# A change to a kernel

A Trainium2 kernel in Tile. Each change is traced through the code before it is run; then its result is given, and at the end why.

## The inputs

From the reference program:

~~~python
D_MODEL = 1024
BATCH = 1
SEQ = 1024
DEPTH = 2
CHUNK = 64
N_META = 16
EPS = 1e-6
GLA_HEADS = 4
GLA_DV = D_MODEL // 2 // GLA_HEADS
GLA_DK = GLA_DV // 2
GLA_LOWRANK = 16
GLA_TAU = 16.0
FOX_DH = 64
FOX_HEADS = D_MODEL // 2 // FOX_DH
Q_BLOCK = 128
FORGET_BIAS_INIT = 4.0
D_FF = 128 * (-(-8 * D_MODEL // (3 * 128)))
CONV_W = 3
GLA_WIDTH = GLA_HEADS * GLA_DV
FOX_WIDTH = FOX_HEADS * FOX_DH
MIX_WIDTH = GLA_WIDTH + FOX_WIDTH
IN_SIZES = (GLA_HEADS * GLA_DK, GLA_HEADS * GLA_DK, GLA_WIDTH, GLA_WIDTH, GLA_LOWRANK,
            FOX_WIDTH, FOX_WIDTH, FOX_WIDTH, FOX_HEADS)
N_IN = sum(IN_SIZES)
kernel_name = "hymba_style_gla_fox_convffn_streaming"
_drawn_inputs = setup_inputs
def setup_inputs(seed: int = 0) -> dict:
    key = jax.random.key(seed)
    ks = jax.random.split(key, 16)
    def nrm(k, shape, scale):
        return jax.random.normal(k, shape, jnp.float32) * scale
    return {
        'x': nrm(ks[0], (BATCH, SEQ, D_MODEL), 1.0),
        'meta_tokens': nrm(ks[1], (N_META, D_MODEL), 1.0),
        'attn_norm': 1.0 + nrm(ks[2], (DEPTH, D_MODEL), 0.02),
        'w_in': nrm(ks[3], (DEPTH, D_MODEL, N_IN), D_MODEL ** -0.5),
        'w_alpha_up': nrm(ks[4], (DEPTH, GLA_LOWRANK, GLA_HEADS * GLA_DK), GLA_LOWRANK ** -0.5),
        'b_alpha': nrm(ks[5], (DEPTH, GLA_HEADS * GLA_DK), 0.1),
        'b_forget': FORGET_BIAS_INIT + nrm(ks[6], (DEPTH, FOX_HEADS), 0.5),
        'gla_norm': 1.0 + nrm(ks[7], (DEPTH, GLA_WIDTH), 0.02),
        'fox_norm': 1.0 + nrm(ks[8], (DEPTH, FOX_WIDTH), 0.02),
        'w_out': nrm(ks[9], (DEPTH, MIX_WIDTH, D_MODEL), MIX_WIDTH ** -0.5),
        'ffn_norm': 1.0 + nrm(ks[10], (DEPTH, D_MODEL), 0.02),
        'w_up': nrm(ks[11], (DEPTH, D_MODEL, 2 * D_FF), D_MODEL ** -0.5),
        'conv_w': nrm(ks[12], (DEPTH, CONV_W, 2 * D_FF), CONV_W ** -0.5),
        'conv_b': nrm(ks[13], (DEPTH, 2 * D_FF), 0.02),
        'w_down': nrm(ks[14], (DEPTH, D_FF, D_MODEL), D_FF ** -0.5),
        'final_norm': 1.0 + nrm(ks[15], (D_MODEL,), 0.02),
    }
def setup_inputs(seed=0):
    import zlib
    import numpy as np
    out = dict(_drawn_inputs(seed))
    spreads = {}
    factors = {'gla_norm': 5.837,
     'fox_norm': 3.224,
     'ffn_norm': 3.241,
     'conv_b': 3.03,
     'final_norm': 2.872}
    for name, (base, spread) in spreads.items():
        noise = np.random.default_rng([zlib.crc32(name.encode()), seed]).standard_normal(out[name].shape)
        drawn = base * np.exp(spread * noise) if base else spread * noise
        out[name] = __import__('jax').numpy.asarray(drawn.astype(out[name].dtype))
    for name, factor in factors.items():
        out[name] = (out[name] * factor).astype(out[name].dtype)
    return out
~~~

## The kernel

This version passes the check below. Parts that the changes do not touch are left out, as marked.

~~~python
from contextlib import ExitStack
import numpy as np
import concourse.bass as bass
import concourse.tile as tile
from concourse import mybir
from concourse._compat import with_exitstack
from concourse.masks import make_identity
F32 = mybir.dt.float32
F32R = mybir.dt.float32r
BF16 = mybir.dt.bfloat16
AF = mybir.ActivationFunctionType
ALU = mybir.AluOpType
AX = mybir.AxisListType
PSUM = bass.MemoryType.PSUM
DRAM = bass.MemoryType.DRAM
D = 1024
SEQ = 1024
DEPTH = 2
META = 16
T = META + SEQ
KD = D // 128
NFF = 22
EPS = 1e-6
BIG = 3.0e38
CH = [(0, 400), (400, 384), (784, 256)]
CH_LAST = [(14, 386), (400, 384), (784, 256)]
# ... lines 27 to 32 stand in the diff
V_AN, V_FN, V_BA, V_CW, V_CB, V_GN, V_XN, V_BF = 0, 8, 16, 18, 150, 194, 198, 202
NV = 203
V_FIN = DEPTH * NV
FGROUPS = [(0, 4), (4, 4), (8, 4), (12, 4), (16, 3), (19, 3)]
NSPLIT = 4
# ... lines 38 to 43 stand in the diff
        return ids
    def drop(self, ids):
# ... lines 46 to 52 stand in the diff
        return Slot(t, id)
    def put(self, *slots):
        for s in slots:
            self.free.append(s.id)
class Slot:
    def __init__(self, t, id):
        self.t, self.id = t, id
    def __getitem__(self, i):
        return self.t[i]
class PsumTags:
    def __init__(self, tags):
        self.tags = tags
    def tile(self, shape, dtype, tag, name):
        pool, bufs = self.tags[tag]
        return pool.tile(shape, dtype, tag=tag, name=name, bufs=bufs)
class Work:
    def __init__(self):
        self.q, self.left, self.boxes, self.debt = [], 0.0, [], 0.0
    def after(self, box):
        i = self.boxes.index(box) + 1
        return self.boxes[i] if i < len(self.boxes) else None
    def add(self, gen, cost):
        self.q.append(gen)
        self.left += cost
    def run(self, us):
        us += self.debt
        while us > 0 and self.q:
            try:
                c = next(self.q[0])
# ... lines 82 to 91 left out
class Kern:
    def __init__(self, ctx, tc, hT0, wm, wd, vec, wau, out):
        self.tc, self.nc, self.ctx = tc, tc.nc, ctx
        self.hT0, self.wm, self.wd, self.wau_d, self.out = hT0, wm, wd, wau, out
        nc = self.nc
        nc.scalar.preload_act_table_set("natural_log_exp_and_others")
        c = ctx.enter_context(tc.tile_pool(name="consts", bufs=1))
        self.vec = c.tile([128, V_FIN + 8], F32, name="vec")
        nc.scalar.dma_start(self.vec[:], vec)
        self.ident = c.tile([128, 128], F32, name="ident")
        make_identity(nc, self.ident[:])
# ... lines 103 to 108 left out
        self.wp = ctx.enter_context(tc.tile_pool(name="w", bufs=3))
        self.slots = Slots()
        self.slots.add(ctx.enter_context(tc.tile_pool(name="slots", bufs=1)), NSLOT, "s")
        dp = ctx.enter_context(tc.tile_pool(name="dr", bufs=1, space=DRAM))
        self.hd = [dp.tile([128, T], F32, name=f"hd{k}") for k in range(KD)]
        self.mixd = [dp.tile([128, T], F32, name=f"mixd{k}") for k in range(KD)]
        self.ogd = [dp.tile([128, T], F32, name=f"ogd{k}") for k in range(4)]
        self.cd = dp.tile([8, T], F32, name="cd")
        self.later = []
        self.att = False
    def v(self, lyr, off, i=0, rows=slice(None)):
        o = lyr * NV + off + i
        return self.vec[rows, o:o + 1]
    def weights(self, src, slots=None):
        nc = self.nc
        nk = src.shape[1]
        parts = []
        if slots:
            HI, LO = slots
        for k0 in range(0, nk, 4):
            n = min(4, nk - k0)
            raw = self.wp.tile([128, 4, 128], F32, tag="raw", name="raw", bufs=4)
            nc.sync.dma_start(raw[:, :n, :], src[:, k0:k0 + n, :])
            if slots:
                hi, lo = HI[:, k0:k0 + 4, :], LO[:, k0:k0 + 4, :]
            else:
                hi = self.wp.tile([128, 4, 128], F32R, tag="hi", name="hi")
                lo = self.wp.tile([128, 4, 128], F32R, tag="lo", name="lo")
            nc.scalar.copy(hi[:, :n, :], raw[:, :n, :])
            eng = nc.gpsimd if self.att else nc.vector
            eng.tensor_tensor(out=lo[:, :n, :], in0=raw[:, :n, :], in1=hi[:, :n, :].bitcast(F32), op=ALU.subtract)
            for k in range(n):
                parts.append((hi[:, k, :], lo[:, k, :]))
        return parts
    def narrow_weights(self, src):
        nc = self.nc
        parts = []
        for k0 in range(0, src.shape[1], 4):
            raw = self.wp.tile([128, 4, 128], F32, tag="raw", name="raw", bufs=4)
            nc.sync.dma_start(raw[:], src[:, k0:k0 + 4, :])
            both = self.wp.tile([128, 4, 128], F32R, tag="hi", name="both")
            nc.scalar.copy(both[:, :, 0:64], raw[:, :, 0:64])
            nc.vector.tensor_tensor(out=both[:, :, 64:128], in0=raw[:, :, 0:64],
                                    in1=both[:, :, 0:64].bitcast(F32), op=ALU.subtract)
            parts += [both[:, k, :] for k in range(4)]
        return parts
    def stream(self, tiles):
        ahead = None
        for i, (src, f) in enumerate(tiles):
            w = ahead if ahead is not None else self.weights(src)
# ... lines 159 to 167 left out
        todo, self.later = self.later, []
        for f in todo:
            f()
    def unit(self, pp, box, src, ks, xs, c0, n, evac, before=None):
# ... lines 172 to 189 left out
    def add_tile(self, work, pp, src, xs, chunks, evac, ks=range(KD), w=None, before=None):
        box = {"src": src, "work": work}
        if w is not None:
            box["w"] = w
        work.boxes.append(box)
        for j, (c0, n) in enumerate(chunks):
            work.add(self.unit(pp, box, src, ks, xs, c0, n, evac, (before or {}).get(j)), len(ks) * 3 * mm_us(n))
# ... lines 197 to 203 left out
        for (c0, n), ps in zip(chunks, pss):
# ... lines 205 to 220 left out
    def norm_feed(self, nm, k, h, c0, n, add=None):
# ... lines 222 to 230 left out
    def norm_square(self, nm, h, c0, n, add=None):
        nc = self.nc
        first = c0 not in nm["fed"]
# ... lines 234 to 237 left out
        else:
            sq = nm["tp"].tile([128, 400], F32, tag="sq", name="sq", bufs=2)
            nc.scalar.activation(sq[:, :n], h, AF.Square)
            (add or nc.gpsimd).tensor_tensor(out=acc, in0=acc, in1=sq[:, :n], op=ALU.add)
    def norm_scale(self, nm, pp, c0, n, tag="mm"):
        nc = self.nc
        r = nm["r"][:, c0:c0 + n]
        if c0 not in nm["done"]:
            nm["done"].add(c0)
            ps = pp.tile([128, 512], F32, tag=tag, name="ssq")
            nc.tensor.matmul(ps[:, :n], self.ones[:], r, start=True, stop=True)
            tp = nm["tp"]
            vv = tp.tile([128, 400], F32, tag="vv", name="vv", bufs=1)
            y0 = tp.tile([128, 400], F32, tag="y0", name="y0", bufs=1)
            a = tp.tile([128, 400], F32, tag="ra", name="ra", bufs=1)
            nc.vector.tensor_scalar(out=vv[:, :n], in0=ps[:, :n], scalar1=1.0 / D, scalar2=EPS,
                                    op0=ALU.mult, op1=ALU.add)
            self.rsqrt(r, vv[:, :n], y0[:, :n], a[:, :n], nm.pop("pin", False))
        return r
    def split(self, hi, lo, src, scale=None):
        nc = self.nc
        if scale is None:
            nc.scalar.copy(hi, src)
            nc.vector.tensor_tensor(out=lo, in0=src, in1=hi.bitcast(F32), op=ALU.subtract)
        else:
            nc.scalar.mul(hi, src, scale)
            nc.vector.scalar_tensor_tensor(out=lo, in0=src, scalar=scale, in1=hi.bitcast(F32),
                                           op0=ALU.mult, op1=ALU.subtract)
# ... lines 266 to 272 left out
    def head(self, tiles, pp, nm, feed):
        s = self.slots
        held, w, waiting = [], [], []
# ... lines 276 to 280 left out
        for j, (c0, n) in enumerate(CH):
            for t, (src, evac) in enumerate(tiles):
# ... lines 283 to 312 left out
                waiting.append((evac, ps, c0, n))
# ... lines 314 to 320 left out
    def gla_products(self, lyr, p, gp, pp, nm, g):
        nc = self.nc
        s = self.slots
        rs = lambda c0, n: self.norm_scale(nm, pp, c0, n)
# ... lines 325 to 335 left out
        def ev_v(hh):
            def ev(ps, c0, n):
                vt = gp.tile([128, 400], F32, tag="vt", name="vt", bufs=3)
# ... lines 339 to 343 left out
    def gv_store(self, gv, gvm, hh):
        nc = self.nc
        def st(t0, nt, src, meta):
# ... lines 347 to 350 left out
        return st
    def to_natural(self, pp, src, c0, n, store):
        nc = self.nc
        t0, t1 = CTILES[[c for c, _ in CH].index(c0)]
        tr = pp.tile([128, 4, 128], F32, tag="tr", name="tr")
        off, meta = 0, t0 == 0
        if meta:
            nc.tensor.transpose(tr[0:META, 3, :], src[:, 0:META], self.ident[:])
            off, t0 = META, 1
        for j in range(t1 - t0):
            nc.tensor.transpose(tr[:, j, :], src[:, off + 128 * j:off + 128 * j + 128], self.ident[:])
        store(t0, t1 - t0, tr[:, :t1 - t0, :], False)
        if meta:
            store(0, 1, tr[0:META, 3, :], True)
    def gla_decay(self, lyr, p, gp, pp, g):
        nc = self.nc
        rem, gk = g["rem"], g["gk"]
        A = gp.tile([128, T], F32, tag="A", name="A")
        B = gp.tile([128, T], F32, tag="B", name="B")
        for c0, n in CH:
            z = pp.tile([128, 512], F32, tag="S", name="z")
# ... lines 372 to 375 left out
        nc.vector.tensor_tensor_scan(out=A[:], data0=self.reset[:], data1=B[:], initial=0.0,
                                     op0=ALU.mult, op1=ALU.add)
        Ar = A[:, META:T].rearrange("p (c t) -> p c t", t=64)
        Br = B[:, META:T].rearrange("p (c t) -> p c t", t=64)
        nc.vector.tensor_tensor(out=Br, in0=Ar[:, :, 63:64].to_broadcast([128, 16, 64]), in1=Ar,
                                op=ALU.subtract)
        nc.vector.tensor_tensor(out=B[:, 0:META], in0=A[:, META - 1:META].to_broadcast([128, META]),
                                in1=A[:, 0:META], op=ALU.subtract)
# ... lines 384 to 386 left out
        nc.vector.tensor_tensor(out=gk[:, :T], in0=gk[:, :T], in1=B[:], op=ALU.mult)
    def gla_steps(self, lyr, p, gp, pp, g, fill):
        nc = self.nc
        gk, gq, gv, gvm, dec = g["gk"], g["gq"], g["gv"], g["gvm"], g["dec"]
        S = None
        tail = []
        for (c0, n), (t0, t1) in zip([(0, META), (META, 384)] + CH[1:], [(0, 1), (1, 4)] + CTILES[1:]):
            nt = t1 - t0
            rows = META if t0 == 0 else 128
            kd = gp.tile([128, 3, 128], F32, tag="kd", name="kd", bufs=2)
            tr = pp.tile([128, 4, 128], F32, tag="tr", name="tr")
            for j in range(nt):
                nc.tensor.transpose(tr[:rows, j, :], gk[:, c0 + 128 * j:c0 + 128 * j + rows], self.ident[:])
            nc.vector.tensor_copy(kd[:rows, :nt, :], tr[:rows, :nt, :])
            fill(0.5)
            chunks = [(0, 0, META, None)] if t0 == 0 else \
                [(j, 64 * b, 64 * b + 64, 2 * (t0 - 1 + j) + b) for j in range(nt) for b in range(2)]
            o = [pp.tile([128, 4, 128], F32, tag=("av", "tr")[hh], name="o") for hh in range(2)]
            us = []
            ub = {}
            for j, r0, r1, c in chunks:
                if r0 not in ub:
                    ub[r0] = pp.tile([128, 4, 128], F32, tag="S", name="u")
                u = ub[r0][:, j, :]
                us.append(u)
                for hh in range(2):
                    val = gvm[:, hh, :] if t0 == 0 else gv[hh][r0:r1, t0 - 1 + j, :]
# ... lines 414 to 416 left out
            for u, (j, r0, r1, c) in zip(us, chunks):
# ... lines 418 to 420 left out
                else:
                    nc.vector.scalar_tensor_tensor(out=Sn[:], in0=S[:], scalar=dec[:, c:c + 1],
                                                   in1=u, op0=ALU.mult, op1=ALU.add)
                S = Sn
                q0 = c0 + 128 * j + r0
                for hh in range(2):
                    nc.tensor.matmul(o[hh][r0:r1, j, :], gq[64 * hh:64 * hh + 64, q0:q0 + r1 - r0],
                                     S[64 * hh:64 * hh + 64, :], start=True, stop=True)
                fill(0.3)
            ons = []
            for hh in range(2):
                ps = o[hh][:rows, :nt, :]
                sq = gp.tile([128, 3, 128], F32, tag="osq", name="osq")
                nc.scalar.activation(sq[:rows, :nt, :], ps, AF.Square)
                vv = gp.tile([128, 3], F32, tag="ovv", name="ovv", bufs=2)
                nc.vector.tensor_reduce(out=vv[:rows, :nt], in_=sq[:rows, :nt, :], axis=AX.X, op=ALU.add)
                nc.vector.tensor_scalar(out=vv[:rows, :nt], in0=vv[:rows, :nt], scalar1=1.0 / 128,
                                        scalar2=EPS, op0=ALU.mult, op1=ALU.add)
                y0 = gp.tile([128, 3], F32, tag="oy", name="oy", bufs=2)[:rows, :nt]
                a = gp.tile([128, 3], F32, tag="oa", name="oa", bufs=2)[:rows, :nt]
                self.rsqrt(y0, vv[:rows, :nt], y0, a)
                on = gp.tile([128, 3, 128], F32, tag="on", name="on", bufs=2)
                nc.vector.tensor_tensor(out=on[:rows, :nt, :], in0=ps,
                                        in1=y0.unsqueeze(2).to_broadcast([rows, nt, 128]), op=ALU.mult)
                ons.append(on)
            fill(3.0)
            for hh in range(2):
                tr = pp.tile([128, 4, 128], F32, tag="tr", name="tr")
                for j in range(nt):
                    nc.tensor.transpose(tr[:, j, :rows], ons[hh][:rows, j, :], self.ident[:rows, :rows])
                og = gp.tile([128, 384], F32, tag="og", name="og", bufs=2)
                nc.scalar.mul(og[:, :n], tr[:].rearrange("p a b -> p (a b)")[:, :n],
                              self.v(lyr, V_GN, 2 * p + hh))
                nc.gpsimd.dma_start(self.ogd[2 * p + hh][:, c0:c0 + n], og[:, :n])
            fill(0.7)
        self.slots.put(gk, gq, *gv)
    def fox_products(self, lyr, p, work, sp, pp, nm, q):
# ... lines 458 to 473 stand in the diff
                nc.scalar.copy(qA[e][own, cs], t[own])
                nc.gpsimd.tensor_tensor(out=qA[e][oth, cs], in0=t[own], in1=qA[e][own, cs].bitcast(F32),
# ... lines 476 to 511 stand in the diff
            nc.vector.tensor_scalar(out=e, in0=x, scalar1=-87.0, scalar2=None, op0=ALU.max)
            nc.scalar.activation(e, e, AF.Exp, scale=-1.0)
            nc.scalar.activation(y, e, AF.Ln, bias=self.ones[:, 0:1])
            nc.scalar.activation(y, y, AF.Exp, scale=-1.0)
            nc.vector.tensor_tensor(out=og, in0=x, in1=og, op=ALU.mult)
            nc.vector.scalar_tensor_tensor(out=e, in0=e, scalar=1.0, in1=y, op0=ALU.add, op1=ALU.mult)
            nc.vector.scalar_tensor_tensor(out=y, in0=e, scalar=-2.0, in1=y, op0=ALU.add, op1=ALU.mult)
            to = e if dst is None else dst[:, c0:c0 + n]
            nc.vector.scalar_tensor_tensor(out=to, in0=y, scalar=-1.0, in1=og, op0=ALU.mult, op1=ALU.mult)
# ... lines 521 to 543 stand in the diff
                                           op0=ALU.add, op1=ALU.min, accum_out=m[:rows, ci:ci + 1])
            Ss.append((S, n))
        nch = len(Ss)
# ... lines 547 to 553 stand in the diff
        if nch > 1:
            nc.vector.tensor_reduce(out=den, in_=d3[:rows, :nch], axis=AX.X, op=ALU.add)
# ... lines 556 to 611 stand in the diff
                                       in1=den[:rows, :nt], op0=ALU.mult, op1=ALU.mult)
        nc.vector.tensor_reduce(out=vv, in_=sq[:rows, :nt], axis=AX.X, op=ALU.add)
        nc.vector.tensor_tensor(out=vv, in0=vv, in1=d2, op=ALU.add)
        fl = (lambda x: x) if nt == 2 else (lambda x: x[:, 0, :])
        self.rsqrt(fl(y0), fl(vv), fl(y0), fl(a), scale=1.0 / 64)
        for ti in range(nt):
            nc.vector.tensor_tensor(out=on[:rows, ti], in0=f[:rows, ti],
                                    in1=y0[:, ti, :].unsqueeze(2).to_broadcast([rows, 2, 64]), op=ALU.mult)
# ... lines 620 to 645 stand in the diff
        def at(slot, kind, f):
            due.setdefault((slot, kind), []).append(f)
        def run(slot, kind):
            for f in due.pop((slot, kind), ()):
                f()
        for n in range(len(steps) + 8):
            if p_next < 5 and n == starts[p_next]:
                work.drain()
                if 0 < p_next < 4:
                    self.fox_free(qs[p_next - 1])
                work = plan(p_next)
                p_next += 1
            fill_us = work.left / max(starts[p_next] - n, 1)
            for kind in ('av0', 'T0'):
                run(n, kind)
            if n < len(steps):
# ... lines 662 to 676 stand in the diff
                if ti == len(tiles) - 1:
                    st[e] = {}
                with self.tc.high_priority(8):
                    Ps = self.fox_scores(e, i, qs[p], cbs[p][e], st["den"][:rows, ti, e:e + 1], ap, pp)
                if i:
                    self.fox_mask(cbs[p][e], i - 1)
                self.fox_schedule(lyr, at, n, p, e, ti, i, tiles, Ps, st, qs[p], ap, pp, mix3)
            parts = [c for c in "12" if (n, "av" + c) in due or (n, "T" + c) in due]
            work.run(fill_us / (1 + len(parts)))
            run(n, "store")
            run(n, "fold")
            for c in parts:
                run(n, "av" + c)
                run(n, "T" + c)
                work.run(fill_us / (1 + len(parts)))
        work.drain()
# ... lines 693 to 699 stand in the diff
        PT = st[e]
# ... lines 701 to 709 stand in the diff
            at(n + 2, f"T{ci}", T_(ci, P))
        if ti == len(tiles) - 1:
            PT["nch"] = len(Ps)
        if ti:
            return
# ... lines 715 to 721 stand in the diff
            st["on"] = self.fox_fold(tiles, st["avs"], st["den"], ap, pp)
        def store():
            self.fox_store(lyr, p, tiles, st["on"], ap, pp, mix3() if p == 3 else None)
        for ci in range(PT["nch"]):
# ... lines 726 to 732 stand in the diff
                tc.tile_pool(name=f"aps1{lyr}", bufs=1, space=PSUM, reuse_waits="tile") as pp1, \
# ... lines 734 to 739 stand in the diff
                self.reset = gp.tile([128, T], BF16, name="reset")
                nc.gpsimd.memset(self.reset[:], 1.0)
                nc.gpsimd.memset(self.reset[:, 0:1], 0.0)
                nc.gpsimd.memset(self.reset[:, META:T].rearrange("p (c t) -> p c t", t=64)[:, :, 0:1], 0.0)
                self.wau = gp.tile([16, DEPTH, 256], F32, name="wau")
                nc.gpsimd.dma_start(self.wau[:], self.wau_d)
                rem = gp.tile([128, T], F32, tag="rem", name="rem")
                lc = gp.tile([128, T], F32, tag="A", name="lc")
                lr = slice(32, 40)
                def ev_rem(ps, c0, n):
                    r = self.norm_scale(nm, pp, c0, n)
                    t = gp.tile([40, 400], F32, tag="rt", name="rt", bufs=2)[:, :n]
                    nc.scalar.copy(t, ps[64:104])
                    nc.vector.tensor_tensor(out=t, in0=ps[0:40], in1=t, op=ALU.add)
# ... lines 754 to 757 left out
                    if c0 + n == T:
                        nc.vector.tensor_tensor_scan(out=lc[lr, :], data0=self.ones[lr, 0:1].to_broadcast([8, T]),
                                                     data1=rem[lr, :], initial=0.0, op0=ALU.mult, op1=ALU.add)
                        nc.gpsimd.dma_start(self.cd[:], lc[lr, :])
                work = Work()
                add = lambda tiles: [self.add_tile(work, pp, src, nm["x"], CH, ev) for src, ev in tiles]
                g = [{"rem": rem}, {"rem": rem}]
                tiles = [(self.wm[lyr, M_REM], ev_rem)] + self.gla_products(lyr, 0, gp, pp, nm, g[0])
                self.head(tiles[:3], pp, nm, fd)
                if fd:
                    fd["end"]()
                add(tiles[3:])
                work.drain()
                self.flush()
                add(self.gla_products(lyr, 1, gp, pp, nm, g[1]))
                self.gla_steps(lyr, 0, gp, pp, g[0], lambda us: work.run(us * 1.6))
                work.drain()
                self.flush()
                self.fox_products(lyr, 0, work, gp, pp, nm, qs[0])
# ... lines 777 to 784 stand in the diff
                    w = Work()
                    if p < 0:
                        return w
                    if p < 3:
                        self.fox_products(lyr, p + 1, w, ap, pp, nm, qs[p + 1])
                        self.gr_products(lyr, p, w, ap, pp, nm)
                    elif p == 3:
                        land = box["land"] = [s.get(F32, f"h{k}") for k in range(KD - 1)]
                        for k in (4, 5, 0, 1, 2):
                            nc.gpsimd.dma_start(land[k][:, :T], self.mixd[k][:])
                        self.gr_products(lyr, 3, w, ap, pp, nm, land[3])
                    elif p == 4:
                        land = box["land"]
                        for c0, n in reversed(CH):
                            nc.gpsimd.dma_start(land[6][:, c0:c0 + n], self.mixd[6][:, c0:c0 + n])
                        for x in nm["x"]:
                            s.put(*x)
                        s.put(nm["r"])
                        mix = box["mix"] = [(s.get(F32R, f"mh{k}"), s.get(F32R, f"ml{k}")) for k in range(KD)]
                        hT = box["hT"] = land + [s.get(F32, "h7")]
                        ready = self.weights(self.wm[lyr, M_WO])
                        def split(j):
                            c0, n = CH[j]
                            for k in KORD:
                                self.split(mix[k][0][:, c0:c0 + n], mix[k][1][:, c0:c0 + n], land[k][:, c0:c0 + n])
                            for m in range(NSPLIT):
                                nc.gpsimd.dma_start(hT[m][:, c0:c0 + n], hsrc[m][:, c0:c0 + n])
                        split(2)
                        for m in range(NSPLIT):
                            def ev(ps, c0, n, m=m):
                                h = hT[m][:, c0:c0 + n]
                                nc.vector.tensor_tensor(out=h, in0=ps, in1=h, op=ALU.add)
                            first = {} if m else {"w": ready, "before": {0: lambda: split(1), 1: lambda: split(0)}}
                            self.add_tile(w, pp, self.wm[lyr, M_WO + m], mix, chunks[::-1], ev, ks=KORD, **first)
                    return w
# ... lines 820 to 825 stand in the diff
        nc = self.nc
        def tile_of(m, k0):
            def ev(ps, c0, n):
                h = hT[m][:, c0:c0 + n]
                nc.vector.tensor_tensor(out=h, in0=ps, in1=h, op=ALU.add)
                self.norm_feed(nm, m, h, c0, n)
            return (self.wm[lyr, M_WO + m][:, k0:KD, :],
                    lambda w: self.dense3(pp, w, mix[k0:], chunks, ev))
        return [tile_of(m, KD - 1 if m < NSPLIT else 0)
                for m in sorted(range(KD), key=lambda m: (m % NSPLIT, -m))]
    def ffn_tiles(self, lyr, nm, hT, pp, fp, chunks, dchunks, acts):
        tc, nc, s = self.tc, self.nc, self.slots
        o0 = dchunks[0][0]
        cur = {}
        def conv(j, half, w):
            idx = j + NFF * half
            hb = fp.tile([128, T + 2], F32, tag="hb", name="hb", bufs=2)
            if o0 == 0:
                nc.vector.memset(hb[:, 0:2], 0.0)
            def ev(ps, c0, n):
                nc.vector.tensor_tensor(out=hb[:, 2 + c0:2 + c0 + n], in0=ps,
                                        in1=self.norm_scale(nm, pp, c0, n), op=ALU.mult)
            self.dense3(pp, w, nm["x"], chunks, ev)
            t = s.get(F32, "cv")
            cw = lambda i: self.v(lyr, V_CW, 44 * i + idx)
            o = t[:, o0:T]
            nc.scalar.activation(o, hb[:, 2 + o0:2 + T], AF.Identity, scale=cw(2),
                                 bias=self.v(lyr, V_CB, idx))
            for i in (1, 0):
                nc.vector.scalar_tensor_tensor(out=o, in0=hb[:, i + o0:i + T], scalar=cw(i), in1=o,
                                               op0=ALU.mult, op1=ALU.add)
            return t
        def up_u(j):
            def f(w):
                cur[j] = conv(j, 0, w)
            return (self.wm[lyr, M_UP + 2 * j], f)
        def up_g(j):
            def f(w):
                u, g = cur.pop(j), conv(j, 1, w)
                uo, go = u[:, o0:T], g[:, o0:T]
                nc.scalar.activation(go, go, AF.Silu)
                nc.vector.tensor_tensor(out=uo, in0=uo, in1=go, op=ALU.mult)
                ah, al = s.get(F32R, "ah"), s.get(F32R, "al")
                self.split(ah[:, o0:T], al[:, o0:T], uo)
                s.put(u, g)
                acts[j] = (ah, al)
                if j == NFF - 1:
                    for x in nm["x"]:
                        s.put(*x)
                    s.put(nm["r"])
                    self.preload = tc.keep_in_program_order(
                        nc.scalar.preload_act_table_set("natural_log_exp_and_others"))
            return (self.wm[lyr, M_UP + 2 * j + 1], f)
        def down(g0, ng, m):
            def f(w):
                def ev(ps, c0, n):
                    h = hT[m][:, c0:c0 + n]
                    nc.vector.tensor_tensor(out=h, in0=ps, in1=h, op=ALU.add)
                self.dense3(pp, w, [acts[j] for j in range(g0, g0 + ng)], CH_DOWN if o0 else dchunks, ev)
                if m == KD - 1:
                    for j in range(g0, g0 + ng):
                        s.put(*acts.pop(j))
            return (self.wd[lyr, m][:, g0:g0 + ng, :], f)
        ups = lambda a, b: [f(j) for j in range(a, b) for f in (up_u, up_g)]
        tiles = ups(0, 4)
# ... lines 891 to 898 left out
    def down_last(self, lyr, hT, pp, dchunks, acts, at_end, es):
        nc, s = self.nc, self.slots
        g0, ng = FGROUPS[-1]
        w, held = [], []
        for m in range(KD):
            if m % 2 == 0:
                pair = [s.get(F32R, "wl", (128, 2, 4, 128), es) for _ in range(2)]
                held += pair
            w.append(self.weights(self.wd[lyr, m][:, g0:g0 + ng, :], [x[:, m % 2, :, :] for x in pair]))
        nxt = at_end()
        a = [acts[j] for j in range(g0, g0 + ng)]
        for c0, n in dchunks:
            for m in range(KD):
# ... lines 912 to 915 left out
                nc.vector.tensor_tensor(out=h, in0=ps[:, :n], in1=h, op=ALU.add)
                final = nxt["gain"] is None
                self.norm_feed(nxt, m, h, c0, n, nc.vector if final and c0 + n == T else None)
                if not final:
                    nc.sync.dma_start(self.hd[m][:, c0:c0 + n], h)
                elif m == 3 and c0 != dchunks[0][0]:
                    self.norm_scale(nxt, pp, *before)
                    if c0 + n < T:
                        self.final(nxt, hT, pp, *before, pool=4)
            if final and c0 + n == T:
                self.norm_scale(nxt, pp, c0, n)
# ... lines 927 to 929 left out
        for x in a:
            s.put(*x)
        s.put(*held)
        return nxt
    def final(self, nm, hT, pp, c0, n, pool=3):
# ... lines 935 to 950 left out
    def run(self):
        tc, nc, s = self.tc, self.nc, self.slots
        nm = self.norm_begin(None, lambda k: self.v(0, V_AN, k))
        def feed(src):
            land = [s.get(F32, "hin") for _ in range(KD)]
            part = lambda j, k: (land[k][:, CH[j][0]:sum(CH[j])], *CH[j])
# ... lines 957 to 966 left out
        for lyr in range(DEPTH):
            last = lyr == DEPTH - 1
            chunks = CH_LAST if last else CH
            mix, hT = self.attention(lyr, nm, hsrc, chunks, feed)
            with tc.tile_pool(name=f"dps{lyr}", bufs=8, space=PSUM, reuse_waits="tile") as pp, \
                    tc.tile_pool(name=f"dense{lyr}", bufs=1, reuse_waits="tile") as fp:
# ... lines 973 to 975 left out
                src, f = tiles[-1]
# ... lines 977 to 1002 left out
def layout(x, meta_tokens, attn_norm, w_in, w_alpha_up, b_alpha, b_forget, gla_norm, fox_norm, w_out,
           ffn_norm, w_up, conv_w, conv_b, w_down, final_norm):
    hT0 = np.concatenate([meta_tokens, x[0]], axis=0).T.reshape(KD, 128, T)
    gq, gk, gv, gr, glr, fq, fk, fv, ff = np.split(w_in, np.cumsum([256, 256, 512, 512, 16, 512, 512, 512]), axis=2)
# ... lines 1007 to 1010 left out
    wm = cols.reshape(DEPTH, KD, 128, N_M, 128).transpose(0, 3, 2, 1, 4)
# ... lines 1012 to 1015 left out
        for off, a in ((V_AN, attn_norm[l]), (V_FN, ffn_norm[l]), (V_BA, b_alpha[l]),
                       (V_CW, conv_w[l].reshape(-1)), (V_CB, conv_b[l]), (V_GN, gla_norm[l]),
                       (V_XN, fox_norm[l])):
# ... lines 1019 to 1025 left out
def kernel(**inputs):
# ... lines 1027 to 1031 left out
    for name, a in layout(**{k: np.asarray(v) for k, v in inputs.items()}).items():
        a = np.ascontiguousarray(a)
        arrays[f"in_{name}_dram"] = a
        args.append(nc.dram_tensor(f"in_{name}_dram", a.shape, mybir.dt.from_np(a.dtype), kind="ExternalInput").ap())
    for i, (shape, dtype) in enumerate(_OUTS):
        dt = mybir.dt.from_np(np.dtype(dtype))
        args.append(nc.dram_tensor(f"out_{i}_dram", shape, dt, kind="ExternalOutput").ap())
# ... lines 1039 to 1043 left out
~~~

## The check

Each version is built for the chip and then run in the instruction-level simulator with its race detector on. The run must end, and the outputs must be finite and agree with the reference within bounds. A version can fail by a data race, a semaphore race, a deadlock, NaN or inf, wrong values, a read of memory that it has not written, or a refusal by the build. The simulator fills memory that was never written with NaN and refuses most reads of bytes that still belong to an earlier tile. Tile gives a tile its slot at its first write; tiles of one tag take their slots in the order in which the code first writes them, while other ready work may be reordered; a deadlock over slots is found when the kernel is built. The race detector takes semaphore waits and drains, with what follows from them, as order. Queue order serves between TensorE's matmuls and transposes, except in the row-tile case below; on another engine it does not order a compute instruction's write after an earlier compute instruction's read, whatever the distance. It also counts as data races, when nothing orders them, two engines on one PSUM bank and 32-partition quadrant, reads included; two matmuls from different row tiles of one tiling mode into one bank and quadrant; and two Pool instructions in which different Q7 cores both read or both write the same 16 partitions, the cores being counted from each operand's start partition. A wait on an engine's compute instruction covers its earlier compute instructions. Most reads of SBUF or PSUM bytes last written under another tensor's name are refused, padding included.

## Change 1, to the kernel above

~~~diff
--- before.py
+++ after.py
@@ -27,6 +27,10 @@
 CH_OUT = [(16, 384), (400, 384), (784, 256)]
 CH_DOWN = [(16, 512), (528, 512)]
 CTILES = [(0, 4), (4, 7), (7, 9)]
+CH_FOX = [(0, 384), (384, 384), (768, 272)]
+NT, SHORT = 8, 16
+P_BUFS = 5
+SCORES = [(0, 512), (512, 512), (1024, SHORT)]
 NSLOT = 33
 M_GK, M_GQ, M_GV, M_GR, M_REM, M_FQ, M_FK, M_FV, M_WO, M_UP = 0, 2, 4, 8, 12, 13, 17, 21, 25, 33
 N_M = M_UP + 2 * NFF
@@ -38,6 +42,7 @@
 class Slots:
     def __init__(self):
         self.free = []
+        self.lent = []
     def add(self, pool, n, prefix):
         ids = [(pool, f"{prefix}{i}") for i in range(n)]
         self.free += ids
@@ -46,7 +51,7 @@
         for i in ids:
             self.free.remove(i)
     def get(self, dtype, name, shape=(128, T), first=()):
-        id = next((i for i in self.free if i in first), self.free[0])
+        id = next((i for i in self.free if i in first), None) or next(i for i in self.free if i not in self.lent)
         self.free.remove(id)
         pool, tag = id
         t = pool.tile(list(shape), dtype, tag=tag, name=name)
@@ -458,16 +463,16 @@
         nc = self.nc
         s = self.slots
         xs = nm["x"]
-        rs = lambda c0, n: self.norm_scale(nm, pp, c0, n)
+        rs = lambda c0, n: nm["r"][:, c0:c0 + n]
         q["qA"] = qA = [s.get(F32R, f"qA{e}") for e in range(2)]
         q["kA"] = kA = [s.get(F32R, f"kA{e}") for e in range(2)]
-        q["kB"] = kB = s.get(F32R, "kB")
-        q["V"] = V = [s.get(F32R, f"V{e}", (128, 8, 2, 64)) for e in range(2)]
-        q["Vm"] = Vm = self.vmp.tile([META, 2, 2, 64], F32R, tag="Vm", name="Vm", bufs=2)
+        q["kL"] = kL = [s.get(F32R, f"kL{e}", first=s.lent) for e in range(2)]
+        q["V"] = V = [s.get(F32R, f"V{e}", (128, NT, 2, 64)) for e in range(2)]
+        q["Vm"] = Vm = self.vmp.tile([SHORT, 2, 2, 64], F32R, tag="Vm", name="Vm", bufs=2)
         lo, hi = slice(0, 64), slice(64, 128)
         def ev_q(ps, c0, n):
             cs = slice(c0, c0 + n)
-            t = sp.tile([128, 400], F32, tag="vt", name="qt", bufs=3)[:, :n]
+            t = sp.tile([128, 400], F32, tag="vt", name="qt", bufs=self.vt_bufs)[:, :n]
             nc.vector.scalar_tensor_tensor(out=t, in0=ps, scalar=-0.125, in1=rs(c0, n),
                                            op0=ALU.mult, op1=ALU.mult)
             for e, (own, oth) in enumerate(((lo, hi), (hi, lo))):
@@ -476,36 +481,41 @@
                                         op=ALU.subtract)
         def ev_k(ps, c0, n):
             cs = slice(c0, c0 + n)
-            t = sp.tile([128, 400], F32, tag="vt", name="kt", bufs=3)[:, :n]
+            t = sp.tile([128, 400], F32, tag="vt", name="kt", bufs=self.vt_bufs)[:, :n]
             nc.vector.tensor_tensor(out=t, in0=ps, in1=rs(c0, n), op=ALU.mult)
             nc.scalar.copy(kA[0][:, cs], t)
-            nc.gpsimd.tensor_tensor(out=kB[:, cs], in0=t, in1=kA[0][:, cs].bitcast(F32), op=ALU.subtract)
+            nc.gpsimd.tensor_tensor(out=kL[0][:, cs], in0=t, in1=kA[0][:, cs].bitcast(F32), op=ALU.subtract)
             if c0 + n == T:
-                for to, x, own in ((kA[1], hi, hi), (kA[1], lo, hi), (kA[0], hi, lo)):
-                    nc.sync.dma_start(to[x, :T].bitcast(F32), kA[0][own, :T].bitcast(F32))
-        def st_v(t0, nt, src, meta):
+                for k in (kA, kL):
+                    for to, x, own in ((k[1], hi, hi), (k[1], lo, hi), (k[0], hi, lo)):
+                        nc.sync.dma_start(to[x, :T].bitcast(F32), k[0][own, :T].bitcast(F32))
+        def natural(vt, c0, n):
+            nt, t0, short = n // 128, c0 // 128, n % 128
+            tr = pp.tile([128, 4, 128], F32, tag="tr", name="tr")
+            for j in range(nt):
+                nc.tensor.transpose(tr[:, j, :], vt[:, 128 * j:128 * j + 128], self.ident[:])
+            if short:
+                nc.tensor.transpose(tr[0:SHORT, 3, :], vt[:, 128 * nt:n], self.ident[:])
             for e in range(2):
-                if meta:
-                    x, h_, l_ = src[:, 64 * e:64 * e + 64], Vm[:, e, 0, :], Vm[:, e, 1, :]
-                else:
-                    x = src[:, :, 64 * e:64 * e + 64]
-                    h_, l_ = V[e][:, t0 - 1:t0 - 1 + nt, 0, :], V[e][:, t0 - 1:t0 - 1 + nt, 1, :]
-                self.split(h_, l_, x)
+                d = slice(64 * e, 64 * e + 64)
+                self.split(V[e][:, t0:t0 + nt, 0, :], V[e][:, t0:t0 + nt, 1, :], tr[:, :nt, d])
+                if short:
+                    self.split(Vm[:, e, 0, :], Vm[:, e, 1, :], tr[0:SHORT, 3, d])
         def ev_v(ps, c0, n):
-            vt = sp.tile([128, 400], F32, tag="vt", name="vt", bufs=3)
+            vt = sp.tile([128, 400], F32, tag="vt", name="vt", bufs=self.vt_bufs)
             nc.vector.tensor_tensor(out=vt[:, :n], in0=ps, in1=rs(c0, n), op=ALU.mult)
-            self.later.append(lambda: self.to_natural(pp, vt, c0, n, st_v))
+            self.later.append(lambda: natural(vt, c0, n))
         for m, ev in ((M_FQ + p, ev_q), (M_FK + p, ev_k), (M_FV + p, ev_v)):
-            self.add_tile(work, pp, self.wm[lyr, m], xs, CH, ev)
+            self.add_tile(work, pp, self.wm[lyr, m], xs, CH_FOX, ev)
     def fox_free(self, q):
-        self.slots.put(*q["qA"], *q["kA"], q["kB"], *q["V"])
+        self.slots.put(*q["qA"], *q["kA"], *q["kL"], *q["V"])
     def gr_products(self, lyr, h, work, ap, pp, nm, dst=None):
         nc = self.nc
         def ev(ps, c0, n):
             og = ap.tile([128, 400], F32, tag="gog", name="gog", bufs=2)
             nc.sync.dma_start(og[:, :n], self.ogd[h][:, c0:c0 + n])
             e = ap.tile([128, 400], F32, tag="ge", name="ge", bufs=1)
-            x = ap.tile([128, 400], F32, tag="vt", name="gx", bufs=3)[:, :n]
+            x = ap.tile([128, 400], F32, tag="vt", name="gx", bufs=self.vt_bufs)[:, :n]
             nc.vector.tensor_tensor(out=x, in0=ps, in1=self.norm_scale(nm, pp, c0, n), op=ALU.mult)
             e, og = e[:, :n], og[:, :n]
             y = ap.tile([128, 400], F32, tag="gy", name="gy", bufs=1)[:, :n]
@@ -521,23 +531,24 @@
             if dst is None:
                 nc.gpsimd.dma_start(self.mixd[h][:, c0:c0 + n], e)
         self.add_tile(work, pp, self.wm[lyr, M_GR + h], nm["x"], CH, ev)
+    @staticmethod
+    def rows_of(i):
+        return SHORT if i == NT else 128
     def fox_scores(self, e, i, q, cb, den, ap, pp):
         nc = self.nc
-        rows = META if i == 0 else 128
-        q0 = 0 if i == 0 else META + 128 * (i - 1)
-        own = slice(64 * e, 64 * e + 64)
-        qs = slice(q0, q0 + rows)
-        kend = META + 128 * i
+        rows = self.rows_of(i)
+        qs = slice(128 * i, 128 * i + rows)
+        kend = 128 * i + rows
         m = ap.tile([128, 3], F32, tag="m", name="m", bufs=4)
         Ss = []
-        for c0, n in CH:
+        for c0, n in SCORES:
             if c0 >= kend:
                 break
             k1 = min(c0 + n, kend)
             n = k1 - c0
             S = pp.tile([128, 512], F32, tag="S", name="S")
             nc.tensor.matmul(S[:rows, :n], q["qA"][e][:, qs], q["kA"][e][:, c0:k1], start=True, stop=False)
-            nc.tensor.matmul(S[:rows, :n], q["qA"][e][own, qs], q["kB"][own, c0:k1], start=False, stop=True)
+            nc.tensor.matmul(S[:rows, :n], q["qA"][e][:, qs], q["kL"][e][:, c0:k1], start=False, stop=True)
             ci = len(Ss)
             nc.vector.tensor_tensor_reduce(out=S[:rows, :n], in0=S[:rows, :n], in1=cb[:rows, c0:k1],
                                            scale=1.0, scalar=(BIG if ci == 0 else m[:rows, ci - 1:ci]),
@@ -547,7 +558,10 @@
         Ps = []
         d3 = den if nch == 1 else ap.tile([128, 3], F32, tag="d3", name="d3", bufs=4)
         for ci, (S, n) in enumerate(Ss):
-            P = ap.tile([128, 400], F32, tag="P", name="P", bufs=7)
+            if ci < 2:
+                P = ap.tile([128, 512], F32, tag="P", name="P", bufs=P_BUFS)
+            else:
+                P = ap.tile([SHORT, SHORT], F32, tag="Ps", name="Ps", bufs=2)
             nc.scalar.activation(P[:rows, :n], S[:rows, :n], AF.Exp, scale=-1.0, bias=m[:rows, nch - 1:nch],
                                  accum_out=(den if nch == 1 else d3[:rows, ci:ci + 1]))
             Ps.append(P)
@@ -556,56 +570,49 @@
         return Ps
     def fox_transposes(self, i, ci, P, PT, qoff, pp):
         nc = self.nc
-        rows = META if i == 0 else 128
-        t0, t1 = CTILES[ci]
-        t1 = min(t1, i + 1)
-        off = 0
+        rows = self.rows_of(i)
+        id_ = self.ident[:rows, :rows]
         tr = pp.tile([128, 4, 128], F32, tag="tr", name="tr")
-        if t0 == 0:
-            off, t0 = META, 1
-        nt = t1 - t0
+        if ci == 2:
+            nc.tensor.transpose(tr[:SHORT, 0, :rows], P[:rows, :SHORT], id_)
+            self.split(PT[2][:, 0, :], PT[2][:, 1, :], tr[:SHORT, 0, :rows])
+            return
+        nt = min(4 * ci + 4, i + 1, NT) - 4 * ci
         for j in range(nt):
-            nc.tensor.transpose(tr[:, j, :], P[:, off + 128 * j:off + 128 * j + 128], self.ident[:])
-        if off:
-            nc.tensor.transpose(tr[:META, 3, :rows], P[:rows, 0:META], self.ident[:rows, :rows])
-        if nt:
-            self.split(PT[ci][:, :nt, 0, qoff:qoff + 128], PT[ci][:, :nt, 1, qoff:qoff + 128], tr[:, :nt, :])
-        if off:
-            self.split(PT["m"][:, 0, qoff:qoff + rows], PT["m"][:, 1, qoff:qoff + rows], tr[:META, 3, :rows])
+            nc.tensor.transpose(tr[:, j, :rows], P[:rows, 128 * j:128 * j + 128], id_)
+        qs = slice(qoff, qoff + rows)
+        self.split(PT[ci][:, :nt, 0, qs], PT[ci][:, :nt, 1, qs], tr[:, :nt, :rows])
     def fox_av(self, e, tiles, q, PT, avs, pp, part):
         nc = self.nc
         if part == 0:
             PT["av"] = pp.tile([128, 256], F32, tag="av", name="av")
         av = PT["av"]
         last = tiles[-1]
-        rows = META if last == 0 else 128
-        width = rows * len(tiles)
-        t0, t1 = CTILES[part]
-        for t in range(t0, min(t1, last + 1)):
+        width = self.rows_of(last) * len(tiles)
+        for t in range(4 * part, min(4 * part + 4, last + 1)):
             a = 0 if t <= tiles[0] else 128
             for i in range(2):
-                if t == 0:
-                    w, x = q["Vm"][:, e, :, :], PT["m"][:, i, a:width]
+                if t == NT:
+                    w, x = q["Vm"][:, e, :, :], PT[2][:, i, :]
                 else:
-                    w = q["V"][e][:, t - 1, :, :]
-                    x = PT[part][:, t - max(t0, 1), i, a:width]
+                    w, x = q["V"][e][:, t, :, :], PT[part][:, t - 4 * part, i, a:width]
                 nc.tensor.matmul(av[:, a:width], w.rearrange("p a b -> p (a b)"), x,
                                  start=(t == 0 and i == 0), stop=(t == last and i == 1))
-        if last < t1:
+        if last < 4 * part + 4:
             nc.scalar.copy(avs[:, e, :width], av[:, :width])
     def fox_fold(self, tiles, avs, den, ap, pp):
         nc = self.nc
         nt = len(tiles)
-        rows = META if tiles[0] == 0 else 128
+        rows = self.rows_of(tiles[0])
         fo = pp.tile([128, 2, 2, 2, 64], F32, tag="av", name="fo")
         for ti in range(nt):
             for e in range(2):
                 nc.tensor.transpose(fo[:rows, ti, e].rearrange("p a b -> p (a b)"),
                                     avs[:, e, rows * ti:rows * ti + rows], self.ident[:])
-        f = ap.tile([128, 2, 2, 64], F32, tag="ff", name="ff", bufs=1)
+        f = ap.tile([128, 2, 2, 64], F32, tag="ff", name="ff", bufs=2)
         nc.scalar.copy(f[:rows, :nt], fo[:rows, :nt, :, 0])
         nc.vector.tensor_tensor(out=f[:rows, :nt], in0=fo[:rows, :nt, :, 1], in1=f[:rows, :nt], op=ALU.add)
-        on = sq = ap.tile([128, 2, 2, 64], F32, tag="fon", name="fon", bufs=1)
+        on = sq = ap.tile([128, 2, 2, 64], F32, tag="ff", name="fon", bufs=2)
         nc.scalar.activation(sq[:rows, :nt], f[:rows, :nt], AF.Square)
         vv, d2, y0, a = (ap.tile([128, 2, 2], F32, tag=f"f{x}", name=f"f{x}", bufs=2)[:rows, :nt] for x in "vdya")
         nc.vector.scalar_tensor_tensor(out=d2, in0=den[:rows, :nt], scalar=64.0 * EPS,
@@ -620,26 +627,26 @@
         return on
     def fox_store(self, lyr, p, tiles, on, ap, pp, mix):
         nc = self.nc
-        rows = META if tiles[0] == 0 else 128
+        rows = self.rows_of(tiles[0])
         n = rows * len(tiles)
         tr = pp.tile([128, 4, 128], F32, tag="tr", name="tr")
         trf = tr[:].rearrange("p a b -> p (a b)")
         for ti in range(len(tiles)):
             nc.tensor.transpose(trf[:, rows * ti:rows * ti + rows],
                                 on[:rows, ti].rearrange("p a b -> p (a b)"), self.ident[:rows, :rows])
-        c0 = 0 if tiles[0] == 0 else META + 128 * (tiles[0] - 1)
+        c0 = 128 * tiles[0]
         if mix is not None:
             self.split(mix[0][:, c0:c0 + n], mix[1][:, c0:c0 + n], trf[:, :n], self.v(lyr, V_XN, p))
             return
-        st = ap.tile([128, 256], F32, tag="fst", name="fst", bufs=1)
+        st = ap.tile([128, 256], F32, tag="ff", name="fst", bufs=2)
         nc.scalar.mul(st[:, :n], trf[:, :n], self.v(lyr, V_XN, p))
         nc.gpsimd.dma_start(self.mixd[4 + p][:, c0:c0 + n], st[:, :n])
     def fox(self, lyr, ap, pp, qs, plan, mix3):
         nc = self.nc
-        groups = ((7, 8), (5, 6), (3, 4), (1, 2), (0,))
+        groups = ((8,), (6, 7), (4, 5), (2, 3), (0, 1))
         steps = [(p, g, e, ti) for p in range(4) for g in range(5) for e in range(2)
                  for ti in reversed(range(len(groups[g])))]
-        first = [steps.index((p, 0, 0, 1)) for p in range(4)]
+        first = [steps.index((p, 0, 0, 0)) for p in range(4)]
         starts = [f + 4 for f in first] + [first[3] + 8, len(steps) + 8]
         cbs, state, due = {}, {}, {}
         work, p_next = plan(-1), 0
@@ -662,15 +669,15 @@
                 p, g, e, ti = steps[n]
                 tiles = groups[g]
                 i = tiles[ti]
-                rows = META if i == 0 else 128
-                if g == 0 and e == 0 and ti == 1:
+                rows = self.rows_of(i)
+                if g == 0 and e == 0:
                     if p:
                         self.slots.put(*cbs[p - 1])
                     cbs[p] = [self.slots.get(F32, "cb") for _ in range(2)]
                     for x in range(2):
                         nc.sync.dma_start(cbs[p][x][:, :T],
                                           self.cd[2 * p + x:2 * p + x + 1, :].to_broadcast([128, T]))
-                        self.fox_mask(cbs[p][x], 8)
+                        self.fox_mask(cbs[p][x], NT)
                 if e == 0 and ti == len(tiles) - 1:
                     state[p, g] = {"den": ap.tile([128, 2, 2], F32, tag="den", name="den", bufs=3)}
                 st = state[p, g]
@@ -693,7 +700,7 @@
         self.slots.put(*cbs[3])
         self.fox_free(qs[3])
     def fox_mask(self, cb, i):
-        rows, q0 = (META, 0) if i == 0 else (128, META + 128 * (i - 1))
+        rows, q0 = self.rows_of(i), 128 * i
         x = cb[:rows, q0:q0 + rows]
         self.nc.gpsimd.tensor_tensor(out=x, in0=x, in1=self.mask[:rows, :rows], op=ALU.add)
     def fox_schedule(self, lyr, at, n, p, e, ti, i, tiles, Ps, st, q, ap, pp, mix3):
@@ -701,9 +708,10 @@
         def T_(ci, P):
             def f():
                 if ti == len(tiles) - 1 and ci == 0:
-                    for key, sh in (("m", [META, 2, 256]), (0, [128, 3, 2, 256]),
-                                    (1, [128, 3, 2, 256]), (2, [128, 2, 2, 256])):
-                        PT[key] = ap.tile(sh, F32R, tag=f"PT{key}", name=f"PT{key}", bufs=1)
+                    for key in range(2):
+                        PT[key] = ap.tile([128, 4, 2, 256], F32R, tag=f"PT{key}", name=f"PT{key}", bufs=1)
+                    if i == NT:
+                        PT[2] = ap.tile([SHORT, 2, SHORT], F32R, tag="PT2", name="PT2", bufs=1)
                 self.fox_transposes(i, ci, P, PT, 128 * ti, pp)
             return f
         for ci, P in enumerate(Ps):
@@ -715,7 +723,9 @@
         def av(ci):
             def f():
                 if e == 0 and ci == 0:
-                    st["avs"] = ap.tile([128, 2, 256], F32, tag="avs", name="avs", bufs=2)
+                    short = tiles[0] == NT
+                    st["avs"] = ap.tile([128, 2, SHORT if short else 256], F32, tag="avS" if short else "avs",
+                                        name="avs", bufs=1)
                 self.fox_av(e, tiles, q, PT, st["avs"], pp, ci)
             return f
         def fold():
@@ -726,7 +736,7 @@
             at(n + 3, f"av{ci}", av(ci))
         if e == 1:
             at(n + 4, "fold", fold)
-            at(n + 6, "store", store)
+            at(n + (8 if tiles[0] == NT else 6), "store", store)
     def attention(self, lyr, nm, hsrc, chunks, feed):
         tc, nc, s = self.tc, self.nc, self.slots
         with tc.tile_pool(name=f"aps{lyr}", bufs=2, space=PSUM, reuse_waits="tile") as pp2, \
@@ -734,6 +744,7 @@
                 tc.tile_pool(name=f"vm{lyr}", bufs=2, reuse_waits="tile") as self.vmp:
             pp = PsumTags({"mm": (pp2, 2), "S": (pp1, 3), "tr": (pp2, 2), "av": (pp1, 1)})
             qs = [{} for _ in range(4)]
+            self.vt_bufs = 3
             with tc.tile_pool(name=f"gla{lyr}", bufs=1, reuse_waits="tile") as gp:
                 nm["tp"] = gp
                 fd = feed(self.wm[lyr, M_REM])
@@ -777,8 +788,10 @@
                 self.gla_steps(lyr, 1, gp, pp, g[1], lambda us: work.run(us * 1.3))
                 work.drain()
                 self.flush()
-            self.att = True
-            with tc.tile_pool(name=f"att{lyr}", bufs=2, reuse_waits="tile") as ap:
+            self.att, self.vt_bufs = True, 2
+            with tc.tile_pool(name=f"att{lyr}", bufs=2, reuse_waits="tile") as ap, \
+                    tc.tile_pool(name=f"lent{lyr}", bufs=1, reuse_waits="tile") as lp:
+                s.lent = s.add(lp, 2, f"a{lyr}_")
                 box = {}
                 KORD = (4, 5, 0, 1, 2, 3, 6)
                 def plan(p):
@@ -820,6 +833,8 @@
                 self.fox(lyr, ap, pp, qs, plan, lambda: box["mix"][KD - 1])
             for m in range(NSPLIT, KD):
                 nc.sync.dma_start(box["hT"][m][:, chunks[0][0]:T], hsrc[m][:, chunks[0][0]:T])
+                s.drop(s.lent)
+                s.lent = []
         self.att = False
         return box["mix"], box["hT"]
     def wout_tiles(self, lyr, mix, hT, pp, chunks, nm):
~~~

### Trace

1. The diff, hunk by hunk.
- Constants: `CH_FOX`, `NT=8`, `SHORT=16`, `P_BUFS=5`, `SCORES`.
- `Slots`: a `lent` list, and `get` skips lent ids unless they are asked for.
- `fox_products`: `rs` reads `nm["r"]` directly. `kB` becomes two `kL` tiles. V is cut at multiples of 128, with `Vm` holding the last 16 tokens. `vt` gets `self.vt_bufs`.
- Scores, transposes, AV, fold and store: query tile i starts at 128*i, and tile 8 has 16 rows. Tags `P`, `Ps`, `PT0/1/2` and `ff` change.
- `fox`: groups `((8,), (6,7), (4,5), (2,3), (0,1))`. `avs` drops to one buffer, `avS` is new, and the short store moves to n+8.
- `attention`: a pool `lent` of two slots, dropped after the fox phase.

2. Slot count. `nm["x"]` and r hold 17. A q set is now 2+2+2+2 = 8, and `cbs` is 2. Two sets at once make 17+16+2 = 35 against 33+2. Which set holds the lent slots? Set 0 is made while `s.lent` is empty (8 ordinary). Set 1 takes both lent (6 ordinary), giving 17+8+6+2 = 33 ordinary. Set 2 comes after `fox_free(qs[0])`, while set 1 holds the lent pair: 8 ordinary, again 33. Set 3 takes the lent pair. plan(3) adds 7: 17+6+2+7 = 32. plan(4) returns 17 and takes 16+1: 32. The count closes exactly.

3. `s.drop(s.lent)` stands inside `for m in range(NSPLIT, KD)`. Trip m=4 removes two ids, and `fox_free(qs[3])` has already put them back. `s.lent = []` makes trips 5 to 7 empty. No get comes between the close of `lp` and the drop.

4. SBUF is tight, so bytes per partition, small tiles rounded to 32. Slots 33*4160 = 137280. `w`: raw 8192, hi and lo 12288. `vm` 2048. Consts: vec 1664, ident 512, ones and mask taken as 512 each (their lines are left out). Subtotal 163008. Lent 8320 gives 171328. att: vt 3200, gog 3200, ge 1600, gy 1600, P 10240, Ps 128, PT 16384+128, avs 2048, avS 128, ff 2048, m 128, d3 128, den 96, the four small f tags 256, in all 41312. The total is 212640 against about 212,800 (the Trainium skill's SBUF page gives 224-16 KiB, about 208 KiB). Room of under 200 B; the hidden consts keep some doubt.

5. Normalisation. Does `rs` read r before it is finished? `head` and the GLA products call `norm_scale` on every `CH` chunk, and `work.drain()` precedes `fox_products`. All 1040 columns are therefore traced as written, and CH_FOX may straddle them.

6. K path. `kL[0]` gets t-kA[0] on all 128 rows. At `c0 + n == T` (768+272) the DMAs copy hi to k[1] hi and lo, then lo over k[0] hi. Both halves of `kL[e]` hold head e's low part, so the second matmul adds qhi·klo + qlo·klo, a slightly better product. Every row is written before a read.

7. V path. Chunk 0: tiles 0..2; 384: 3..5; 768: nt=2, t0=6, short=16. The short transpose writes `tr[0:16,3,:]` from `vt[:,256:272]`, and `Vm` takes it. V has 8 tiles, all written. With two `vt` buffers, one deferred tile and one new one fit; the flush inside `unit` is in left-out lines.

8. Scores. i=8: kend=1040, widths 512, 512, 16. i=7: kend 1024, and the third breaks at 1024>=1024. i=3: one chunk. Masking: block 8 first, then `fox_mask(..., i-1)` after tile i has read its columns unmasked. The descending order holds for each e.

9. Transposes: i=8 gives nt 4, 4, then PT[2] as 16x16. i=5, ci=1: min(8,6,8)-4 = 2. i=0: 1. AV: tiles (6,7), t=7 uses a=128, so tile 6's unwritten half is not read. (4,5) at t=5 likewise; (0,1) at t=1 likewise. i=8: parts 0 and 1 do not copy (8<8 is false), part 2 does with `Vm` on 16 partitions. `start` comes only at t=0, on the full width, so the bits are cleared once per group.

10. P buffers: at the scores of slot n+2, T0(n) has been traced. Live are P1(n), two of n+1 and two new: 5. `Ps` needs 2 and has 2. `den`: starts f-4, f, f+2 are live together, 3 of 3.

11. The `av` tag has one buffer. For a normal group, fold is at n0+7 and the next AV at n0+8. At the seam between heads, group (0,1) ends at step f-1, so fold is at f+3. The short group's step f puts av0, av1 and av2 at f+3 too. The loop runs av0, then fold, then av1 and av2. Does `fo` wait for ever on `av`? `fo` is second in the tag and waits until av2's copy is done. av1 and av2 need PT tiles, V and `Vm`, all traced earlier, and `avS`, a tag that fold does not read. They do not need `fo`, so they are ready work and may pass the fold's transposes. No cycle results. In the version before, slot n+2 of a head's first tiles wanted 2+3+3 = 8 P tiles out of 7, which needed the same freedom.

12. Had the short group used `avs`, its copy would have waited on the fold and the fold on `av`. `tag="avS" if short else "avs"` separates them. Elsewhere `avs` is folded at n0+7 before its next write at n0+8.

13. PT with one buffer: short e=0 T at f+2, AV at f+3; e=1 T0 at f+3 follows av0, and T1 and T2 follow av1 and av2. The order of reads before next writes holds.

14. `ff` with two buffers: store runs before fold in a slot. At f+5, st replaces a finished f, then f and `on` follow. The short `on` waits until f+9, and no fold lies between. At f+9 its store precedes the fold.

15. `mix3()` needs `box["mix"]`, made by plan(4) at first[3]+8. The short store for p=3 is at f+9, which is after. Stores cover 0..1024 in 256s and 1024..1040. mixd[6] is last stored at f+5 and loaded at f+8.

16. Freeing: the last AV of head p-1 is at f+2, and `fox_free` comes at f+4. The cb tiles are returned at f after their last read at f-1.

17. No fault is found. The riskiest access is the fold's write to `av` amid an open accumulation, closed by the separate `avS` tag and by AV work that does not need the fold. The second risk is under 200 bytes of room. The forecast is a pass, with a refusal for space or a slot deadlock as the remaining doubts.

Verdict before the run: it passes the check (chance of passing: 77 in 100).

### Result

The version passed the check. It also gave the right result on a Trainium2 chip.

## Why change 1 passed

A near version deadlocked:

~~~text
DeadlockException: Deadlock detected!
Tile h7_6328 (needed by I-7111, InstDMACopy from kernel.py::833) is waiting for a slot of tag 's15' of pool 'slots' (bufs=1); all of that tag's slots are held by xl7_117.
Tile cb_4461 (needed by I-4463, InstDMACopy from kernel.py::678) is waiting for a slot of tag 's25' of pool 'slots' (bufs=1); all of that tag's slots are held by cb_3255.
Tile cb_4462 (needed by I-4465, InstDMACopy from kernel.py::678) is waiting for a slot of tag 's26' of pool 'slots' (bufs=1); all of that tag's slots are held by cb_3256.
[cut]
~~~

From that version to this one:

~~~diff
--- before.py
+++ after.py
@@ -724,5 +724,7 @@
             def f():
                 if e == 0 and ci == 0:
-                    st["avs"] = ap.tile([128, 2, 256], F32, tag="avs", name="avs", bufs=1)
+                    short = tiles[0] == NT
+                    st["avs"] = ap.tile([128, 2, SHORT if short else 256], F32, tag="avS" if short else "avs",
+                                        name="avs", bufs=1)
                 self.fox_av(e, tiles, q, PT, st["avs"], pp, ci)
             return f
~~~

The weak point is the seam between heads. Group (0,1) takes its last step at f-1, so its fold runs at slot f+3. The short group's step f puts av0, av1 and av2 there too, and the loop runs av0, fold, av1, av2. `av` has one buffer (`"av": (pp1, 1)`). The accumulator opened in av0 takes it, and `fo` must wait until av2's `nc.scalar.copy(avs[:, e, :width], av[:, :width])` has read it.

With one `avs` buffer for both groups, that copy needs the slot that the fold's transposes have yet to read, and those transposes need `av`: a cycle. `tag="avS" if short else "avs"` gives the copy its own slot, so av1, av2 and the copy can go ahead of the fold.

The near version differs only in these lines. Its message prints waits on `h7_6328`, `cb_4461` and `cb_4462`, and the part that might name `avs` or `av` is cut. The printed waits are likely consequences: the next head's `cb` tiles wait for `cb_3255` and `cb_3256`, whose readers are stuck behind the stalled work. The rule is the one given under "The check": a slot is given at first write, in code order within a tag, while other ready work may be reordered.

The trace in hindsight. The forecast was right. Steps 11 and 12 decided it: they place fold and the short AV in slot f+3 and name the very cycle that the near version's lines allow. The recount agrees: 17+8+6+2 = 33 ordinary slots; 163008+8320+41312 = 212640 bytes against about 212,800, with under 200 left; five `P` tiles live; three `den`; `fo` second in `av`. The build settles the two doubts kept in step 17, space and a slot deadlock. Step 4 took the sizes of `ones` and `mask` as a guess, and steps 5 and 7 leaned partly on left-out lines of `head` and `unit`; the pass bears out their conclusions, not the exact byte sum.

To carry over. When a tile tag is cut to one buffer or the group order changes, list at each seam the single-buffer tags in code order, and check that the work that must release one does not itself need a slot held by the work waiting for it.
